# A change to a kernel

A Trainium2 kernel in raw Bass. Each change is traced through the code before it is run; then its result is given, and at the end why.

## The inputs

From the reference program:

~~~python
D_MODEL = 1024
BATCH = 1
SEQ = 256
DEPTH = 2
DEC_BATCH = 8
DEC_SEQ = 4
PAST_LEN = 2048
PAGE_SIZE = 128
GLA_HEADS = 4
GLA_DK = 64
GLA_DV = 128
GLA_RANK = 16
GLA_TAU = 16.0
GLA_CHUNK = 64
GMLP_GROUPS = 4
GMLP_WIDTH = 512
GMLP_CHUNK = 128
CONV_WIDTH = 512
CONV_K = 31
SWA_HEADS = 8
SWA_KV_HEADS = 2
SWA_GROUP = SWA_HEADS // SWA_KV_HEADS
SWA_HEAD_DIM = 64
WINDOW = 128
ROPE_DIM = SWA_HEAD_DIM // 4
ROPE_THETA = 500000.0
N_BRANCH = 4
BRANCH_WIDTH = 512
FFN_HIDDEN = ((8 * D_MODEL // 3 + 255) // 256) * 256
IN_SPLITS = (GLA_HEADS * GLA_DK, GLA_HEADS * GLA_DK, GLA_HEADS * GLA_DV, GLA_HEADS * GLA_DV, GLA_RANK,
             GMLP_WIDTH, GMLP_WIDTH, CONV_WIDTH, CONV_WIDTH,
             SWA_HEADS * SWA_HEAD_DIM, SWA_KV_HEADS * SWA_HEAD_DIM, SWA_KV_HEADS * SWA_HEAD_DIM)
IN_COLS = sum(IN_SPLITS)
NORM_EPS = 1e-6
LN_EPS = 1e-5
kernel_name = "hybrid_gla_gmlp_conv_swa_step"
~~~

The reference program's inputs, by name, type and shape:

~~~text
x_prompt: float32 [1, 256, 1024]
x_sample: float32 [8, 4, 1024]
state_gla: float32 [2, 8, 4, 64, 128]
state_conv: float32 [2, 8, 30, 512]
cache_swa_k: float32 [2, 8, 128, 2, 64]
cache_swa_v: float32 [2, 8, 128, 2, 64]
norm1_g: float32 [2, 1024]
w_in: float32 [2, 1024, 4368]
b_in: float32 [2, 4368]
w_alpha2: float32 [2, 16, 256]
b_alpha: float32 [2, 256]
gla_norm_g: float32 [2, 128]
gmlp_ln_g: float32 [2, 512]
gmlp_ln_b: float32 [2, 512]
w_spatial: float32 [2, 4, 128, 128]
b_spatial: float32 [2, 4, 128]
conv_w: float32 [2, 31, 512]
conv_b: float32 [2, 512]
conv_ln_g: float32 [2, 512]
conv_ln_b: float32 [2, 512]
q_norm_g: float32 [2, 64]
k_norm_g: float32 [2, 64]
sinks: float32 [2, 8]
w_gate: float32 [2, 1024, 4096]
b_gate: float32 [2, 4096]
w_branch: float32 [2, 4, 512, 1024]
w_out: float32 [2, 1024, 1024]
norm2_g: float32 [2, 1024]
w_gate_up: float32 [2, 1024, 5632]
w_down: float32 [2, 2816, 1024]
~~~

## The kernel

This version passes the check below. Parts that the changes do not touch are left out, as marked.

~~~python
import math
from contextlib import ExitStack
import concourse.bass as bass
import numpy as np
from concourse import mybir
DEPTH, D_MODEL, SEQ, DEC_B, DEC_T, PAST = 2, 1024, 256, 8, 4, 2048
WIN, HD, CONV_K, CONV_W = 128, 64, 31, 512
FFN = 2816
IN_COLS = 4368
P = 128
TS = DEC_B * DEC_T
T = SEQ + TS
KC = D_MODEL // P
HC = FFN // P
NSEG = SEQ // 64
# ... lines 16 to 18 left out
C_A, C_G, D_Q, D_K, D_V, A_Q, A_K, A_V, A_R, B_U, B_V = 0, 4, 8, 12, 13, 14, 16, 18, 22, 26, 30
NZ = 34
# ... lines 21 to 25 left out
G0 = Z0 + NZ
# ... lines 27 to 56 left out
for _name, _n in (("eps6", 1), ("eps5", 1), ("heads", TS), ("of_head", P), ("ident", P), ("upper", P), ("band", 2 * P),
                  ("new", 2 * (P + TS)), ("seg", T), ("cos", T), ("sin", T),
                  ("gla", 64), ("gla_s", TS), ("of_b", 4 * DEC_B), ("of_4", 2), ("rep", TS), ("spread", P)):
    CONST_AT[_name] = _cols
    _cols += _n
CONSTS = _cols
# ... lines 63 to 77 stand in the diff
UNSCALED = 5
X_SPLIT = KC - 1
FIRST_CONSTS = CONST_AT["heads"]
# ... lines 81 to 86 stand in the diff
def bank_of(t):
    return t % 2 if t < TB else (t - TB) % 4
def turn_of(t):
    return t // 2 if t < TB else (t - TB) // 4 + (TB // 2 if bank_of(t) < 2 else 0)
def trunk_program(nc, dram):
# ... lines 92 to 94 left out
    with ctx:
# ... lines 96 to 101 left out
        zg = nc.alloc_sbuf_tensor_at("zg", [P, NZ + 4 * KC, T], f32, offset=over_at)
# ... lines 103 to 114 left out
        work = sb("work", [6144])
# ... lines 116 to 121 left out
        w_a2 = sb("w_a2", [2 * P])
# ... lines 123 to 133 left out
        lr = sb("lr", [T])
# ... lines 135 to 137 left out
        ps = ctx.enter_context(nc.psum_tensor("ps", [P, 8, 512], f32))
        def p(name, i=0, n=1):
            at = PARAM_AT[name] + i
            return prm[:, at:at + n]
        def c(name, n=None, i=0):
            at = CONST_AT[name] + i
            return cst[:, at:at + (n or P)]
# ... lines 145 to 147 left out
        sq5 = work[:, 0:5 * T].rearrange("p (c t) -> p c t", t=T)
        r5 = work[:, 5 * T:10 * T].rearrange("p (c t) -> p c t", t=T)
        prob = work[:, 0:3072]
        prob_t = work[:, 3072:6144]
        prob0 = prob[:, 0:1024].rearrange("p (h k) -> p h k", k=P)
        prob1 = prob[:, 1024:3072].rearrange("p (h k) -> p h k", k=2 * P)
        prob0_t = prob_t[:, 0:1024].rearrange("p (h k) -> p h k", k=P)
# ... lines 155 to 167 stand in the diff
        k_tok = work[:, 2816:3328].rearrange("p (a n) -> p a n", a=2)
        k_tok_s = work[:, 3328:3584]
        att_s = work[:, 3584:3712].rearrange("p (h i) -> p h i", h=4)
# ... lines 171 to 173 left out
        old_out = work[:, 2048:2304]
# ... lines 175 to 202 left out
        dve_link, act_link = sem("dve_link"), sem("act_link")
        x_in = [sem(f"x_in{i}") for i in range(4)]
        raw0_in, hi_half, lo_half = sem("raw0_in"), sem("hi_half"), sem("lo_half")
        const_in, prm_in, w_lr_in, small_in, hist_in, kv_in, state_in = (
            sem(n) for n in ("const_in", "prm_in", "w_lr_in", "small_in", "hist_in", "kv_in", "state_in"))
# ... lines 208 to 210 left out
        def E(name):
            if name not in ev:
                ev[name] = sem(name)
            return ev[name]
        def steps_of(place):
            def at(step):
                while place[0] < STEP[step]:
                    yield
# ... lines 219 to 243 left out
        def _(sp):
            def row(name, i):
                return dram[name][i:i + 1].rearrange("a p n -> (a p) n")
            def load(src, g, units):
                slot = g % RING
                if g >= RING:
                    wait_lo(sp, g - RING)
                sp.dma_start(raw[:, slot, 0:units * UNIT], src).then_inc(raw_in[slot], 16)
            def params(l):
                sp.dma_start(prm[:, :], row("params", l)).then_inc(prm_in, 16)
# ... lines 254 to 256 left out
            def small_loads(l, i):
                if i == 0:
                    sp.dma_start(w_lr[:, :, :], row("w_lr", l).rearrange("p (c n) -> p c n", n=32)).then_inc(w_lr_in, 16)
# ... lines 260 to 263 left out
                elif i == 2:
                    sp.dma_start(w_a2[:, :], row("w_a2", l)).then_inc(small_in, 16)
                    sp.dma_start(w_sp[:, :, :], row("w_sp", l).rearrange("p (g t) -> p g t", g=4)).then_inc(small_in, 16)
                    sp.dma_start(b_sp[:, :, :], row("b_sp", l).rearrange("p (g t) -> p g t", g=4)).then_inc(small_in, 16)
                elif i == 3:
                    sp.dma_start(k_hist, row("k_hist", l)).then_inc(kv_in, 16)
                elif i == 4:
                    sp.dma_start(kv[:, 1024:2048], row("v_hist", l)).then_inc(kv_in, 16)
# ... lines 272 to 281 left out
            for l in range(DEPTH):
                g0 = l * BLOCKS
                for b in range(NZ):
# ... lines 285 to 288 left out
                    if b in (24, 30):
                        old, new = ("cache_k", "k_sample") if b == 24 else ("cache_v", "v_sample")
                        sp.dma_start(dram[new][l:l + 1].rearrange("a b t n -> (a b) t n")[:, 0:WIN - DEC_T, :],
                                     dram[old][l:l + 1].rearrange("a b t n -> (a b) t n")[:, DEC_T:WIN, :])\
                            .then_inc(cached, 16)
                def value_rows(q):
                    for j in range(4):
# ... lines 296 to 307 stand in the diff
                    load(row("w_out", l * KC + b), g0 + O0 + b, 8)
                sp.wait_ge(E("gv_done"), 4 * (l + 1))
                sp.dma_start(row("gmlp_v", l).rearrange("p (c t) -> p c t", c=4), z[:, B_V:B_V + 4, SEQ:T]).then_inc(stored, 16)
                sp.wait_ge(E("state_done"), l + 1)
                sp.dma_start(row("gla_prompt", l), state[:, :, :].rearrange("p a v -> p (a v)")).then_inc(stored, 16)
                sp.wait_ge(E("state_s_done"), l + 1)
                sp.dma_start(row("gla_sample", l), kv[:, :]).then_inc(stored, 16)
                sp.wait_ge(E("conv_h"), l + 1)
                sp.dma_start(row("conv_prompt", l).rearrange("p (c t) -> p c t", c=4), hist_p[:, :, SEQ:SEQ + HIST]).then_inc(stored, 16)
                sp.dma_start(row("conv_sample", l), hist_s[:, :, :, :].rearrange("p c b t -> p (c b t)")).then_inc(stored, 16)
                sp.wait_ge(E("qk_done"), l + 1)
                sp.dma_start(row("k_prompt", l), z[:, D_K, WIN:SEQ]).then_inc(stored, 16)
                sp.wait_ge(E("qk_sq"), l + 1)
                sp.dma_start(row("v_prompt", l), z[:, D_V, WIN:SEQ]).then_inc(stored, 16)
# ... lines 322 to 342 left out
        def _(pe):
# ... lines 344 to 363 left out
            def mixers(l, l1):
# ... lines 365 to 376 left out
                for k in range(KC):
                    part = slice(32 * (k % 4), 32 * (k % 4) + 32)
                    mm = pe.matmul(ps[part, 6, 0:T], w_lr[:, k, :], sq[:, k, :], start=k < 4, stop=k >= 4)
                mm.then_inc(E("lr_sums"), 1)
# ... lines 381 to 398 stand in the diff
                pe.transpose(ps[0:TS, 6, 3 * P:4 * P], z[:, D_K, SEQ:T], c("ident")).then_inc(E("tok_turned"), 1)
                for j in range(4):
                    for kvh in range(2):
                        r = slice(64 * kvh, 64 * kvh + 64)
# ... lines 403 to 405 left out
                for half in range(2):
                    if half:
# ... lines 408 to 410 left out
                        for b in range(DEC_B):
                            g = slice(TS * (b % 4), TS * (b % 4) + TS)
                            col = (b // 4) * (P + TS)
                            pe.matmul(ps[g, 6, col:col + P], q_smp[:, b, :], k_hist[:, b * P:(b + 1) * P], start=True, stop=True)
                        for b in range(DEC_B):
                            g = slice(TS * (b % 4), TS * (b % 4) + TS)
                            col = (b // 4) * (P + TS) + P
                            mm = pe.matmul(ps[g, 6, col:col + TS], q_smp[:, b, :], z[:, D_K, SEQ:T], start=True, stop=True)
                        mm.then_inc(E("smp_scores"), 1)
# ... lines 420 to 427 left out
                yield from at("probs_s_turned")
                pe.wait_ge(E("probs_s"), l1)
                for h in range(2):
                    pe.transpose(ps[:, 6, h * P:(h + 1) * P], prob_s[:, h, 0:P], c("ident"))
# ... lines 432 to 444 stand in the diff
                for kvh in range(2):
                    r = slice(64 * kvh, 64 * kvh + 64)
# ... lines 447 to 449 left out
                for b in range(DEC_B):
                    for kvh in range(2):
                        r = slice(64 * kvh, 64 * kvh + 64)
                        at_b = 32 * (b % 4) + 16 * kvh
                        mm = pe.matmul(out[r, b], v_hist[:, b, r],
                                       prob_st[:, b // 4, at_b:at_b + 16].rearrange("p (j t) -> p j t", j=4),
                                       start=False, stop=b == DEC_B - 1, skip_group_check=True)
                mm.then_inc(E("smp_pv"), 1)
# ... lines 458 to 464 stand in the diff
                for turn in range(9):
                    for q in range(4):
                        keys = [(0, k) for k in range(q + 1)] + [(1, k) for k in range(q, q + 5)]
                        if turn >= len(keys):
                            continue
                        rows = slice(TS * q, TS * q + TS)
# ... lines 471 to 481 left out
                mm.then_inc(E("prompt_pv"), 1)
                yield from at("v_turn")
                pe.wait_ge(E("smp_od"), l1)
# ... lines 485 to 488 left out
                pe.wait_ge(E("prompt_od"), l1)
# ... lines 490 to 494 left out
                pe.wait_ge(E("v_copied"), l1)
                pe.wait_ge(E("k_neg_done"), l1)
                for hp in range(2):
                    for ch in range(0, NSEG, 2):
                        for par in range(2):
                            r = slice(64 * par, 64 * par + 64)
                            for odd in range(2):
                                tok = slice((ch + odd) * 64, (ch + odd) * 64 + 64)
                                col = (hp * 2 + ch // 2) * 64
# ... lines 504 to 510 left out
                mm.then_inc(E("att_in"), 1)
                yield from at("k_turn")
                pe.wait_ge(E("k_last_done"), l1)
# ... lines 514 to 524 left out
                pe.wait_ge(E("k_copied"), l1)
                for h in range(4):
                    for a in range(2):
# ... lines 528 to 542 stand in the diff
                    out = ps[:, 2 + ch // 2, :].rearrange("p (h i) -> p h i", h=4)
                    for k in range(2):
                        mm = pe.matmul(out[:, 2 * k:2 * k + 2, 64 * (ch % 2):64 * (ch % 2) + 64], state[:, k, :],
# ... lines 546 to 557 stand in the diff
                yield from at("smp_old")
                pe.wait_ge(state_in, l1 * 16)
                pe.wait_ge(E("q_own_done"), l1)
# ... lines 561 to 566 left out
                mm.then_inc(E("smp_old"), 1)
                yield from at("smp_out")
                pe.wait_ge(E("old_out"), l1)
# ... lines 570 to 575 left out
                mm.then_inc(E("smp_out"), 1)
# ... lines 577 to 599 left out
                for i in range(2):
                    for k in range(2):
                        for j in range(4):
                            r = slice(TS * j, TS * j + TS)
                            for par in range(2):
                                o, at_h = slice(64 * par, 64 * par + 64), k * P + 64 * par
                                h = 2 * k + par
                                col = (2 * i + k) * P
# ... lines 608 to 641 left out
            for l in range(DEPTH):
# ... lines 643 to 678 left out
                for t in range(4 * KC):
                    wait_lo(pe, g0 + G0 + t)
# ... lines 681 to 762 left out
        def _(act):
# ... lines 764 to 766 left out
            def link(ins, l):
                ins.then_inc(act_link, 1)
                chain[0] += 1
                act.wait_ge(act_link, chain[0])
# ... lines 771 to 780 left out
            def drain_gate(l, t):
                wait_block(act, l, G0 + t)
                act.activation(gate[:, t, :], ps[:, t % 2, 0:T], ACT.Identity, bias=p("b_gate", t)).then_inc(bank_free[t % 2], 1)
            def logs():
                act.preload_act_table_set("natural_log_exp_and_others")
            def rstd(l, out, sums, n, eps, event):
                for o, v in zip(out, sums):
                    ins = act.activation(o, v, ACT.Ln, scale=1.0 / n, bias=c(eps, 1)[0:o.shape[0]])
                link(ins, l)
                for o in out:
                    ins = act.activation(o, o, ACT.Exp, scale=-0.5)
                ins.then_inc(E(event), 1)
# ... lines 793 to 797 left out
            def conv_out(l, half):
                act.wait_ge(E("conv_sums"), 2 * l + half + 1)
                if half == 0:
                    act.wait_ge(E("conv_samples"), l + 1)
                    for k in range(4):
                        act.activation(z[:, C_A + k, SEQ:T], z[:, C_A + k, SEQ:T], ACT.Identity, bias=p("conv_b", k))
                for i in range(2):
                    k = 2 * half + i
                    ins = act.activation(z[:, C_A + k, 0:SEQ], ps[:, 7, i * SEQ:(i + 1) * SEQ], ACT.Identity, bias=p("conv_b", k))
                ins.then_inc(E("conv_out"), 1)
            def mixers(l, l1):
# ... lines 809 to 824 left out
                for t in (D_V - 1, D_V):
                    wait_drained(act, l, TZ + t)
                act.activation(sq5, z[:, D_Q:D_Q + 5, :], ACT.Square).then_inc(E("qk_sq"), 1)
# ... lines 828 to 834 stand in the diff
                act.activation(vs[0:TS, :, :].rearrange("p a n -> p (a n)"), ps[0:TS, 6, 2 * P:4 * P], ACT.Copy)\
                    .then_inc(E("tok_copied"), 1)
                for kvh in range(2):
                    r = slice(64 * kvh, 64 * kvh + 64)
# ... lines 839 to 841 left out
                for blk, src, sums in ((0, prob0, "exp0"), (1, prob1, "exp1")):
                    if blk:
# ... lines 844 to 848 left out
                        act.activation(small[:, 2, 16:18], small[:, 2, 16:18], ACT.Exp).then_inc(E("exp_s"), 1)
# ... lines 850 to 856 left out
                    ins = act.activation(small[:, 2, 8 * blk:8 * blk + 8], small[:, 2, 8 * blk:8 * blk + 8], ACT.Exp)
                    ins.then_inc(E(sums), 1)
                yield from at("probs_s_copied")
                act.wait_ge(E("probs_s_turned"), l1)
# ... lines 861 to 870 stand in the diff
                    .then_inc(E("smp_od"), 1)
                act.dma_start(kv[:, :], dram["state"][l:l + 1].rearrange("a p n -> (a p) n")).then_inc(state_in, 16)
                yield from at("prompt_od")
                act.wait_ge(E("prompt_pv"), l1)
                for blk in range(2):
                    ins = act.activation(
# ... lines 877 to 899 stand in the diff
                act.activation(v_heads, ps[:, 3, 2 * P:3 * P], ACT.Copy)
                act.activation(k_tok_s, ps[:, 3, 0:2 * P], ACT.Copy).then_inc(E("k_copied"), 1)
                yield from at("gelu")
                for t in (NZ - 2, NZ - 1):
# ... lines 904 to 907 left out
                act.wait_ge(E("smp_old"), l1)
                act.activation(old_out, ps[:, 6, 0:2 * P], ACT.Copy).then_inc(E("old_out"), 1)
# ... lines 910 to 912 left out
                for a in range(2):
                    act.wait_ge(E("chunk_out"), l * NSEG + 2 * a + 2)
                    act.activation(gla_o[:, :, a * P:(a + 1) * P], ps[:, 2 + a, :].rearrange("p (h i) -> p h i", h=4), ACT.Copy)
                act.wait_ge(E("smp_out"), l1)
# ... lines 917 to 927 left out
                act.activation(gla_rs, gla_rs, ACT.Exp, scale=-0.5).then_inc(E("gla_rstd"), 1)
                act.activation(rs_m[:, :], rs_m[:, :], ACT.Exp, scale=-0.5).then_inc(E("cv_rstd"), 1)
                yield from at("r_silu")
                act.activation(z[:, A_R:A_R + 4, :], z[:, A_R:A_R + 4, :], ACT.Silu).then_inc(E("r_silu"), 1)
                yield from at("c_silu")
                act.wait_ge(E("cv_scaled"), l1)
                for k in range(4):
                    ins = act.activation(z[:, C_A + k, :], z[:, C_A + k, :], ACT.Silu, scale=p("conv_g", k),
                                         bias=p("conv_lb", k))
# ... lines 937 to 952 left out
                for k in range(4):
                    act.wait_ge(E("gm_scaled"), 4 * l + k + 1)
                    act.activation(z[:, B_V + k, :], z[:, B_V + k, :], ACT.Identity, scale=p("gmlp_g", k),
                                   bias=p("gmlp_b", k)).then_inc(E("gv_done"), 1)
# ... lines 957 to 969 left out
            def normed_part(which, k):
                act.activation(x_hi[:, k, :], x[:, k, :], ACT.Copy, scale=p(f"norm{which}", k)).then_inc(xh_done, 1)
            def xn_part(l, k):
# ... lines 973 to 976 left out
                act.activation(x_hi[:, k, :], sq[:, k, :], ACT.Copy, scale=p("norm1", k)).then_inc(xh_done, 1)
# ... lines 978 to 1000 left out
            for l in range(DEPTH):
# ... lines 1002 to 1019 left out
                for t in range(4 * KC):
                    if t == 0:
                        drain_z(l, NZ - 1)
# ... lines 1023 to 1087 left out
        def _(dve):
# ... lines 1089 to 1091 left out
            def link(ins, l):
                ins.then_inc(dve_link, 1)
                chain[0] += 1
                dve.wait_ge(dve_link, chain[0])
# ... lines 1096 to 1101 left out
            def merged_part(l, k):
                dve.wait_ge(xh_done, x_part_at(l, MG + k))
                dve.tensor_tensor(m_lo[:, k, :], gate[:, k, :], m_hi[:, k, :].bitcast(f32), ALU.subtract).then_inc(xl_done, 1)
            def branch_input(l, k, src):
                hi, lo = branch_part(k)
                dve.wait_ge(xh_done, x_part_at(l, BR + k))
                dve.tensor_tensor(lo, src, hi.bitcast(f32), ALU.subtract).then_inc(xl_done, 1)
            def normed_part(count, which, k):
                dve.wait_ge(xh_done, count)
                dve.scalar_tensor_tensor(out=x_lo[:, k, :], in0=x[:, k, :], scalar=p(f"norm{which}", k),
                                         in1=x_hi[:, k, :].bitcast(f32), op0=ALU.mult, op1=ALU.subtract).then_inc(xl_done, 1)
            def parts_of(src, event):
                link(dve.tensor_copy(part_hi, src), 0)
                dve.tensor_tensor(part_lo, src, part_hi.bitcast(f32), ALU.subtract).then_inc(E(event), 1)
# ... lines 1116 to 1125 left out
            def conv(l, l1):
# ... lines 1127 to 1133 left out
                for k in range(4):
                    ins = dve.scalar_tensor_tensor(out=hist_s[:, k, :, HIST:EXT],
# ... lines 1136 to 1154 left out
                before = [0, 0]
                for half in range(2):
                    if half:
# ... lines 1158 to 1163 stand in the diff
                            src = hist_p[:, k, tap:tap + SEQ]
                            acc = ps[:, 7, i * SEQ:(i + 1) * SEQ]
                            w = p("conv_w", k * CONV_K + tap)
                            if tap:
                                dve.wait_ge(dve_link, before[i])
                                ins = dve.scalar_tensor_tensor(out=acc, in0=src, scalar=w, in1=acc, op0=ALU.mult, op1=ALU.add)
# ... lines 1170 to 1185 left out
            def layer_norm(l, l1, tile, mean_bank, squared, name):
# ... lines 1187 to 1190 left out
                dve.scalar_tensor_tensor(out=t4, in0=bcast(ps[:, mean_bank, 0:T], 4), scalar=-1.0 / 512, in1=t4,
                                         op0=ALU.mult, op1=ALU.add).then_inc(E(f"{name}_centred"), 1)
# ... lines 1193 to 1213 left out
            def mixers(l, l1, conv_steps):
                dve.wait_ge(const_in, 16)
                yield
# ... lines 1217 to 1223 stand in the diff
                link(dve.stream_shuffle(r5, z[:, D_Q:D_Q + 5, :], TURN), l)
# ... lines 1225 to 1230 stand in the diff
                                         scalar=HD ** -0.5, in1=bcast(c("band", P, P), 8), op0=ALU.mult, op1=ALU.add)\
                    .then_inc(E("prob0_in"), 1)
                dve.wait_ge(E("prob0_in"), l1)
                link(dve.tensor_reduce(small[:, 0, 0:8], prob0, AX.X, ALU.max), l)
                softmax_in(l, l1, slice(0, 8), "shift0")
                yield
                dve.wait_ge(E("smp_scores"), l1)
# ... lines 1238 to 1243 left out
                for half in range(2):
                    dve.wait_ge(E("scores1"), 2 * l + half + 1)
                    ins = dve.scalar_tensor_tensor(
# ... lines 1247 to 1253 left out
                dve.wait_ge(E("exp0"), l1)
                softmax_out(l, l1, slice(0, 8), prob0, "probs0")
                dve.wait_ge(E("probs0"), l1)
                dve.transpose(prob0_t, prob0).then_inc(E("probs0_turned"), 1)
                yield
                dve.wait_ge(E("exp_s"), l1)
                softmax_out(l, l1, slice(16, 18), prob_s, "probs_s")
                yield
                dve.wait_ge(E("exp1"), l1)
                softmax_out(l, l1, slice(8, 16), prob1, "probs1")
                dve.wait_ge(E("probs1"), l1)
# ... lines 1265 to 1288 stand in the diff
                    dve.scalar_tensor_tensor(out=qz[r, par:4:2, :], in0=z[r, A_Q:A_Q + 2, :], scalar=64 ** -0.5, in1=e_pos[r, :, :],
                                             op0=ALU.mult, op1=ALU.mult)
                dve.wait_ge(E("e_neg_done"), l1)
# ... lines 1292 to 1299 stand in the diff
                    for odd in range(2):
                        r = slice(64 * odd, 64 * odd + 64)
                        for hp in range(2):
                            dve.tensor_tensor(attz[r, 2 * hp + par, :, 64 * odd:64 * odd + 64],
                                              ps[r, 4 + par, hp * P:(hp + 1) * P].rearrange("p (a i) -> p a i", a=2),
                                              c("gla", 64)[r].unsqueeze(1).to_broadcast([64, 2, 64]), ALU.mult)
                    for h in (par, 2 + par):
                        r = slice(TS * h, TS * h + TS)
                        ins = dve.tensor_tensor(att_s[r, h, :], ps[r, 4 + par, 256:256 + TS], c("gla_s", TS)[r], ALU.mult)
                ins.then_inc(E("att_done"), 1)
                dve.wait_ge(E("k_copied"), l1)
# ... lines 1311 to 1313 left out
                link(dve.memset(q_own, 0.0), l)
                for k in range(2):
                    ins = dve.tensor_copy(q_own[:, k, :, 8 * k:8 * k + 8].rearrange("p b (h t) -> p h b t", h=2),
                                          qz[:, 2 * k:2 * k + 2, SEQ:T].rearrange("p h (b t) -> p h b t", t=DEC_T))
# ... lines 1318 to 1324 stand in the diff
                        ins = dve.tensor_copy(state[:, :, :].rearrange("p a v -> p (a v)"), ps[:, 4, 0:2 * P])
                    else:
# ... lines 1327 to 1333 stand in the diff
                    yield
                for _ in conv_steps:
                    pass
                dve.wait_ge(E("conv_out"), 2 * l + 2)
# ... lines 1338 to 1340 left out
                dve.nop().then_inc(E("state_step"), 1)
                dve.wait_ge(E("smp_old"), l1)
                last = e_pos[:, :, SEQ:T].rearrange("p a (b t) -> p b a t", t=DEC_T)[:, :, :, DEC_T - 1:DEC_T]
                for k in range(2):
                    ins = dve.tensor_tensor(s_smp[:, :, k, :], s_smp[:, :, k, :], last[:, :, k, :].to_broadcast([P, DEC_B, P]), ALU.mult)
# ... lines 1346 to 1349 left out
                for h in range(0, 4, 2):
                    ins = dve.scalar_tensor_tensor(out=g_tmp[:, h:h + 2, :], in0=gla_o[:, h:h + 2, :], scalar=p("gla_g"),
# ... lines 1352 to 1355 left out
                dve.tensor_tensor(z[:, A_R:A_R + 4, :], z[:, A_R:A_R + 4, :], g_tmp, ALU.mult).then_inc(E("a_out"), 1)
# ... lines 1357 to 1362 left out
                dve.tensor_tensor(new, new, ps[:, 2:6, :].rearrange("p j (i n) -> p i j n", i=2), ALU.add).then_inc(E("smp_added"), 1)
# ... lines 1364 to 1367 left out
            def gmlp(l, l1):
# ... lines 1369 to 1386 left out
                dve.wait_ge(small_in, l1 * 48)
                for a in range(2):
                    ins = dve.tensor_tensor(g_tmp[:, :, a * P:(a + 1) * P], ps[:, 4 + a, :].rearrange("p (g t) -> p g t", g=4), b_sp[:, :, :], ALU.add)
                for g in range(4):
                    ins = dve.tensor_tensor(g_tmp[:, g, SEQ:T].rearrange("p (b t) -> p b t", t=DEC_T),
# ... lines 1392 to 1417 left out
            for n in (4, 2, 1):
                ins = dve.tensor_tensor(sq[:, 0:n, :], sq[:, 0:n, :], sq[:, n:2 * n, :], ALU.add)
# ... lines 1420 to 1426 left out
            for l in range(DEPTH):
# ... lines 1428 to 1441 left out
                for k in range(KC):
                    dve.wait_ge(xh_done, x_part_at(l, XN + k))
                    dve.scalar_tensor_tensor(out=x_lo[:, k, :], in0=sq[:, k, :], scalar=p("norm1", k),
                                             in1=x_hi[:, k, :].bitcast(f32), op0=ALU.mult, op1=ALU.subtract).then_inc(xl_done, 1)
# ... lines 1446 to 1451 left out
                dve.tensor_scalar(lr[:, :], ps[:, 6, 0:T], p("b_lr"), None, ALU.add).then_inc(E("lr_ready"), 1)
# ... lines 1453 to 1489 left out
                for t in range(KC):
                    wait_block(dve, l, O0 + t)
                    dve.tensor_tensor(x[:, t, :], ps[:, t % 4, 0:T], x[:, t, :], ALU.add).then_inc(bank_free[t % 4], 1)
# ... lines 1493 to 1518 left out
                for t in range(KC):
# ... lines 1520 to 1522 left out
                    dve.tensor_tensor(x[:, t, :], ps[:, t % 4, 0:T], x[:, t, :], ALU.add).then_inc(bank_free[t % 4], 1)
# ... lines 1524 to 1528 left out
        def _(pool):
            def add_squares(n):
                for k in range(1, KC):
# ... lines 1532 to 1534 left out
                    pool.tensor_tensor(sq[:, 0, :], sq[:, 0, :], sq[:, k, :], ALU.add).then_inc(squares, 1)
            pool.wait_ge(raw0_in, 32)
            pool.wait_ge(x_in[3], 16)
            for i in range(KC - X_SPLIT):
# ... lines 1539 to 1543 left out
                pool.tensor_tensor(x_lo[:, k, :], sq[:, k, :], x_hi[:, k, :].bitcast(f32), ALU.subtract).then_inc(E("x_pool"), 1)
# ... lines 1545 to 1576 left out
def constants():
# ... lines 1578 to 1610 left out
    rows, group = np.arange(P) % TS, np.arange(P) // TS
# ... lines 1612 to 1617 left out
def kernel(**inputs):
# ... lines 1619 to 1621 left out
    L = DEPTH
# ... lines 1623 to 1627 left out
    heads = np.arange(8).reshape(2, 4).T.reshape(-1)
# ... lines 1629 to 1654 left out
    w_a2 = np.zeros((L, 4, 32, 2 * P), np.float32)
    w_a2[:, :, 0:16] = a["w_alpha2"][:, None]
    w_a2 = w_a2.reshape(L, P, 2 * P)
# ... lines 1658 to 1703 left out
~~~

## The check

Each version is built for the chip and then run in the instruction-level simulator with its race detector on. The run must end, and the outputs must be finite and agree with the reference within bounds. A version can fail by a data race, a semaphore race, a deadlock, NaN or inf, wrong values, a read of memory that it has not written, or a refusal by the build. The simulator fills memory that was never written with NaN and refuses most reads of bytes that still belong to an earlier tile.

## Change 1, to the kernel above

~~~diff
--- before.py
+++ after.py
@@ -63,15 +63,15 @@
 STEP = dict(
     chunk1=44, chunk2=45, chunk3=46, gla_spread=53, n1_sums=0, n1_rstd=0, n1_sums0=3, n1_rstd0=3, c_gate0=12,
     lr_sums=8, c_gate=8, qk_sq=14, qk_sums=14, qk_rstd=3, qk_turned=15, scores0=25, tok_copied=27, scores1=9,
-    exp0=20, exp1=25, prompt_pv=26, prompt_od=25, smp_scores=27, conv0=35,
-    conv1=48, exp_s=33, probs_s_turned=35, probs_s_copied=32, smp_pv=36, smp_od=36, decay_in=24, decay_log=22,
-    v_copied=40, decay_exp=35, att_in=41, k_copied=43, gelu=46, chunks=43, smp_old=33, old_out=44, smp_out=47,
+    exp0=20, exp1=30, prompt_pv=36, prompt_od=37, smp_scores=27, conv0=40,
+    conv1=48, exp_s=29, probs_s_turned=32, probs_s_copied=33, smp_pv=26, smp_od=36, decay_in=24, decay_y=16, decay_log=17,
+    v_copied=38, decay_exp=35, att_in=39, k_copied=43, gelu=46, chunks=43, smp_old=33, old_out=44, smp_out=47,
     gla_o=37, cv_mean=49, cv_sq=50, smp_update0=57, smp_update1=58, gla_sums=52, gla_rstd=52, cv_var=39, r_silu=54,
     c_silu=56, a_parts=51, gates0=60, gm_mean=60, gm_sq=61, gm_var=63, gv_done=64, gv_turned=65, gv_copied=68,
     mixed=68, gates1=62, gates2=63, gates3=72, gm_add=1, gm_centre=6, gm_add2=0, gm_scale=2, w_bd=3, b_out=68,
     in1=66, in2=66, in3=73, v_turn=37, k_turn=42)
-CONV_RUNS = (8, 1, 0, 2, 5, 2, 0, 2, 4, 1, 12, 3, 4, 3, 1, 4, 6, 5, 2, 4, 9, 10, 8, 9, 10, 7, 3, 8, 2, 0, 3, 5,
-             2, 0, 5, 1, 0, 11, 2, 4, 2, 3, 6, 5, 0, 6, 7, 4, 13, 0, 11, 13, 7, 3)
+CONV_RUNS = (8, 1, 0, 0, 0, 6, 2, 0, 4, 4, 3, 0, 6, 6, 3, 4, 11, 5, 2, 4, 9, 10, 8, 9, 10, 7, 3, 8, 2, 0, 0, 3,
+             5, 2, 0, 5, 4, 3, 0, 2, 6, 3, 4, 8, 0, 6, 7, 4, 13, 0, 11, 13, 7, 3)
 STORES_PER_LAYER = 9
 ORDER = (0, 3, 2, 1)
 FIRST = SLOT // 2
@@ -81,6 +81,7 @@
 WARM_UP = 27
 CONSTS_AT = 6
 GLA_BANKS = (2, 3, 6, 7)
+QUARTER = T // 4
 TURN = [(p + 8) % 16 if p < 16 else p for p in range(32)]
 BRANCH_IN = ((A_R, "a_out"), (D_Q, "prompt_od"), (C_A, "c_out"), (B_U, "b_out"))
 SPLIT_STEPS = {"in1": 1, "in2": 2, "in3": 3}
@@ -155,13 +156,14 @@
         prob1_t = prob_t[:, 1024:3072].rearrange("p (h k) -> p h k", k=2 * P)
         v_rows = zg[:, NZ + 4 * KC - 4:NZ + 4 * KC, :].rearrange("p a t -> p (a t)")[:, 0:1024]\
             .rearrange("p (c n) -> p c n", n=P)
-        decay_y = zg[:, NZ + 3 * KC:NZ + 3 * KC + 2, :]
+        decays = zg[:, NZ + 3 * KC:NZ + 3 * KC + 2, :]
+        to_last = zg[:, NZ + 3 * KC + 2:NZ + 3 * KC + 4, :]
         c_free = zg[:, C_G:C_G + 4, :].rearrange("p a t -> p (a t)")
         prob_s = c_free[:, 0:2 * (P + TS)].rearrange("p (h k) -> p h k", h=2)
         prob_st = c_free[:, 320:320 + 2 * P].rearrange("p (h r) -> p h r", h=2)
         prob_nt = c_free[:, 576:576 + 2 * P].rearrange("p (h r) -> p h r", h=2)
         gl = work[:, 0:2304].rearrange("p (a c t) -> p a c t", a=4, t=T)
-        bcum, e_pos, k_neg, e_last = gl[:, 0], gl[:, 1], gl[:, 2], gl[:, 3]
+        e_pos, k_neg = gl[:, 1], gl[:, 2]
         v_tok = zg[:, C_G:C_G + 4, :].rearrange("p a t -> p (a t)")[:, 0:1024]\
             .rearrange("p (a n) -> p a n", a=2)
         v_tok_s = work[:, 2304:2816]
@@ -296,12 +298,12 @@
                         sp.dma_start(v_rows[TS * q:TS * q + TS].rearrange("p (a j) n -> p a j n", j=4)[:, :, j, :],
                                      vt[TS * j:TS * j + TS, :, :]).then_inc(E("v_rows_in"), 16)
                 for b in range(4 * KC):
-                    load(row("w_gate", l * 4 * KC + b), g0 + G0 + b, 8)
                     if b == 0:
                         sp.wait_ge(E("tok_copied"), l + 1)
                     if b < 2:
                         value_rows(2 * b)
                         value_rows(2 * b + 1)
+                    load(row("w_gate", l * 4 * KC + b), g0 + G0 + b, 8)
                 for b in range(2 * KC):
                     load(row("w_branch", l * 2 * KC + b), g0 + BR0 + b, 8)
                 for b in range(KC):
@@ -381,18 +383,30 @@
                 yield from at("qk_sums")
                 pe.wait_ge(E("qk_sq"), l1)
                 pe.wait_ge(E("lr_ready"), l1)
-                for k in range(5):
-                    r = slice(TS * (k % 4), TS * (k % 4) + TS)
-                    mm = pe.matmul(ps[r, 2 + k // 4, 0:T], c("heads", TS), sq5[:, k, :], start=True, stop=True)
+                for k in range(4):
+                    r = slice(TS * k, TS * k + TS)
+                    pe.matmul(ps[r, 2, 0:T], c("heads", TS), sq5[:, k, :], start=True, stop=True)
+                for q in range(4):
+                    r = slice(TS * q, TS * q + TS)
+                    mm = pe.matmul(ps[r, 3, 0:QUARTER], c("heads", TS), sq5[:, 4, q * QUARTER:(q + 1) * QUARTER],
+                                   start=True, stop=True)
                 mm.then_inc(E("qk_sums"), 1)
                 yield from at("qk_turned")
+                pe.wait_ge(small_in, l1 * 48)
+                for k in range(2):
+                    mm = pe.matmul(ps[:, 6 + k, 0:T], w_a2[:, k * P:(k + 1) * P], lr[:, :], start=True, stop=True)
+                mm.then_inc(E("decay_in"), 1)
                 pe.wait_ge(E("qk_rstd"), l1)
-                for k in range(5):
-                    r = slice(TS * (k % 4), TS * (k % 4) + TS)
-                    mm = pe.matmul(ps[:, 2 + k, 0:T], c("of_head")[r], r5[r, k // 4, :], start=True, stop=True)
+                for k in range(4):
+                    r = slice(TS * k, TS * k + TS)
+                    pe.matmul(ps[:, 2 + k, 0:T], c("of_head")[r], r5[r, 0, :], start=True, stop=True)
+                for q in range(4):
+                    r = slice(TS * q, TS * q + TS)
+                    mm = pe.matmul(ps[:, 2 + q, T:T + QUARTER], c("of_head")[r], r5[r, 1, 0:QUARTER], start=True, stop=True)
                 mm.then_inc(E("qk_sums"), 1)
                 yield from at("scores0")
                 pe.wait_ge(E("qk_done"), l1)
+                pe.wait_ge(E("decay_y"), l1)
                 for k in range(2):
                     pe.transpose(ps[:, 6, k * P:(k + 1) * P], z[:, D_V, k * P:(k + 1) * P], c("ident"))
                 pe.transpose(ps[0:TS, 6, 2 * P:3 * P], z[:, D_V, SEQ:T], c("ident"))
@@ -432,13 +446,6 @@
                 for h in range(2):
                     mm = pe.transpose(ps[0:TS, 6, 2 * P + h * P:3 * P + h * P], prob_s[:, h, P:P + TS], c("ident"))
                 mm.then_inc(E("probs_s_turned"), 1)
-                yield from at("decay_in")
-                pe.wait_ge(E("shift1"), l1)
-                pe.wait_ge(E("lr_ready"), l1)
-                pe.wait_ge(small_in, l1 * 48)
-                for k in range(2):
-                    mm = pe.matmul(ps[:, 2 + k, 0:T], w_a2[:, k * P:(k + 1) * P], lr[:, :], start=True, stop=True)
-                mm.then_inc(E("decay_in"), 1)
                 yield from at("smp_pv")
                 pe.wait_ge(E("probs_s_copied"), l1)
                 out = ps[:, 6, 0:P].rearrange("p (j b t) -> p b j t", j=4, b=DEC_B)
@@ -458,7 +465,6 @@
                 yield from at("prompt_pv")
                 pe.wait_ge(E("probs0_turned"), l1)
                 pe.wait_ge(E("probs1_turned"), l1)
-                pe.wait_ge(E("decay_y"), l1)
                 pe.wait_ge(E("v_rows_in"), l1 * 256)
                 heads0 = prob0_t.rearrange("p (v j) k -> p v j k", v=2)
                 heads1 = prob1_t.rearrange("p (i v u) k -> p v i u k", v=2, u=2)
@@ -528,15 +534,16 @@
                         mm = pe.matmul(ps[:, 2 + a, h * P:(h + 1) * P], v_tok[:, a, h * P:(h + 1) * P], attz[:, h, a, :],
                                        start=h == 0, stop=False, skip_group_check=True)
                 mm.then_inc(E("chunk_out"), 1)
-                def updates(a):
-                    for k in range(2):
-                        for odd in range(2):
-                            rows = slice(64 * odd, 64 * odd + 64)
-                            for par in range(2):
-                                o, at_h = slice(64 * par, 64 * par + 64), k * P + 64 * par
-                                h = 2 * k + par
-                                mm = pe.matmul(ps[o, 4 + odd, k * P:(k + 1) * P], k_tok[rows, a, at_h:at_h + 64],
-                                               v_tok[rows, a, h * P:(h + 1) * P], start=True, stop=True)
+                def updates():
+                    for a in range(2):
+                        for k in range(2):
+                            for odd in range(2):
+                                rows = slice(64 * odd, 64 * odd + 64)
+                                for par in range(2):
+                                    o, at_h = slice(64 * par, 64 * par + 64), k * P + 64 * par
+                                    h, col = 2 * k + par, (2 * a + k) * P
+                                    mm = pe.matmul(ps[o, 4 + odd, col:col + P], k_tok[rows, a, at_h:at_h + 64],
+                                                   v_tok[rows, a, h * P:(h + 1) * P], start=True, stop=True)
                     mm.then_inc(E("update"), 1)
                 def from_state(ch):
                     pe.wait_ge(E("state_step"), l * NSEG + ch)
@@ -546,12 +553,10 @@
                                        qz[:, 2 * k:2 * k + 2, ch * 64:ch * 64 + 64], start=False, stop=True,
                                        skip_group_check=True)
                     mm.then_inc(E("chunk_out"), 1)
-                updates(0)
+                updates()
                 yield from at("chunk1")
                 from_state(1)
                 yield from at("chunk2")
-                pe.wait_ge(E("state_step"), l * NSEG + 2)
-                updates(1)
                 from_state(2)
                 yield from at("chunk3")
                 from_state(3)
@@ -828,7 +833,17 @@
                 yield from at("qk_rstd")
                 logs()
                 act.wait_ge(E("qk_sums"), 2 * l + 1)
-                rstd(l, [r5[:, 0, :], r5[0:TS, 1, :]], [ps[:, 2, 0:T], ps[0:TS, 3, 0:T]], HD, "eps6", "qk_rstd")
+                rstd(l, [r5[:, 0, :], r5[:, 1, 0:QUARTER]], [ps[:, 2, 0:T], ps[:, 3, 0:QUARTER]], HD, "eps6", "qk_rstd")
+                yield from at("decay_y")
+                act.wait_ge(E("decay_in"), l1)
+                for k in range(2):
+                    ins = act.activation(decays[:, k, :], ps[:, 6 + k, 0:T], ACT.Identity, bias=p("b_alpha", k))
+                ins.then_inc(E("decay_y"), 1)
+                yield from at("decay_log")
+                act.wait_ge(E("decay_y"), l1)
+                link(act.activation(to_last, decays, ACT.Abs), l)
+                link(act.activation(to_last, to_last, ACT.Exp, scale=-1.0), l)
+                act.activation(to_last, to_last, ACT.Ln, bias=1.0).then_inc(E("decay_log"), 1)
                 yield from at("tok_copied")
                 act.wait_ge(E("tok_turned"), l1)
                 act.activation(vt[:, :, :].rearrange("p a n -> p (a n)"), ps[:, 6, 0:2 * P], ACT.Copy)
@@ -861,10 +876,14 @@
                 act.activation(c_free[:, 320:576], ps[:, 6, 0:2 * P], ACT.Copy)
                 act.activation(c_free[0:TS, 576:832], ps[0:TS, 6, 2 * P:4 * P], ACT.Copy)\
                     .then_inc(E("probs_s_copied"), 1)
-                act.wait_ge(E("decay_in"), l1)
-                for k in range(2):
-                    ins = act.activation(decay_y[:, k, :], ps[:, 2 + k, 0:T], ACT.Identity, bias=p("b_alpha", k))
-                ins.then_inc(E("decay_y"), 1)
+                yield from at("decay_exp")
+                act.wait_ge(E("decay_sum"), l1)
+                act.wait_ge(E("probs0_turned"), l1)
+                act.wait_ge(E("probs1_turned"), l1)
+                act.activation(e_pos, decays, ACT.Exp, scale=1.0 / 16).then_inc(E("e_pos_done"), 1)
+                act.activation(k_neg, decays, ACT.Exp, scale=-1.0 / 16).then_inc(E("e_neg_done"), 1)
+                act.wait_ge(E("last_diff"), l1)
+                act.activation(to_last, to_last, ACT.Exp, scale=1.0 / 16).then_inc(E("e_last_done"), 1)
                 yield from at("smp_od")
                 act.wait_ge(E("smp_pv"), l1)
                 act.activation(z[:, D_Q:D_Q + 4, SEQ:T], ps[:, 6, 0:P].rearrange("p (j q) -> p j q", j=4), ACT.Copy)\
@@ -877,23 +896,12 @@
                         z[:, D_Q:D_Q + 4, blk * P:(blk + 1) * P].rearrange("p j (q n) -> p q j n", q=4),
                         ps[:, 2:6, blk * P:(blk + 1) * P].rearrange("p q (j n) -> p q j n", j=4), ACT.Copy)
                 ins.then_inc(E("prompt_od"), 1)
-                yield from at("conv0")
-                conv_out(l, 0)
-                yield from at("decay_log")
-                act.wait_ge(E("decay_y"), l1)
-                link(act.activation(e_pos, decay_y, ACT.Abs), l)
-                link(act.activation(e_pos, e_pos, ACT.Exp, scale=-1.0), l)
-                act.activation(e_pos, e_pos, ACT.Ln, bias=1.0).then_inc(E("decay_log"), 1)
                 yield from at("v_copied")
                 act.wait_ge(E("v_turned"), l1)
                 act.activation(v_tok, ps[:, 4:6, :], ACT.Copy)
                 act.activation(v_tok_s, ps[:, 6, :], ACT.Copy).then_inc(E("v_copied"), 1)
-                yield from at("decay_exp")
-                act.wait_ge(E("decay_sum"), l1)
-                act.activation(e_pos, bcum, ACT.Exp, scale=1.0 / 16).then_inc(E("e_pos_done"), 1)
-                act.activation(k_neg, bcum, ACT.Exp, scale=-1.0 / 16).then_inc(E("e_neg_done"), 1)
-                act.wait_ge(E("last_diff"), l1)
-                act.activation(e_last, e_last, ACT.Exp, scale=1.0 / 16).then_inc(E("e_last_done"), 1)
+                yield from at("conv0")
+                conv_out(l, 0)
                 yield from at("k_copied")
                 act.wait_ge(E("k_turned"), l1)
                 act.activation(k_tok, ps[:, 2, :].rearrange("p (a n) -> p a n", a=2), ACT.Copy)
@@ -1158,6 +1166,7 @@
                         dve.wait_ge(E("conv_out"), 2 * l + 1)
                     else:
                         dve.wait_ge(E("n1_rstd"), l1)
+                        dve.wait_ge(E("decay_y"), l1)
                     for tap in range(CONV_K):
                         for i in range(2):
                             k = 2 * half + i
@@ -1217,7 +1226,8 @@
                 dve.wait_ge(E("qk_sums"), 2 * l + 2)
                 dve.scalar_tensor_tensor(out=z[:, D_Q:D_Q + 4, :], in0=z[:, D_Q:D_Q + 4, :], scalar=p("q_g"), in1=ps[:, 2:6, 0:T],
                                          op0=ALU.mult, op1=ALU.mult)
-                dve.scalar_tensor_tensor(out=z[:, D_K, :], in0=z[:, D_K, :], scalar=p("k_g"), in1=ps[:, 6, 0:T],
+                keys = z[:, D_K, :].rearrange("p (q n) -> p q n", q=4)
+                dve.scalar_tensor_tensor(out=keys, in0=keys, scalar=p("k_g"), in1=ps[:, 2:6, T:T + QUARTER],
                                          op0=ALU.mult, op1=ALU.mult).then_inc(E("qk_normed"), 1)
                 yield
                 dve.wait_ge(E("qk_normed"), l1)
@@ -1225,6 +1235,20 @@
                 link(dve.tensor_tensor(r5, r5, bcast(c("sin", T), 5), ALU.mult), l)
                 link(dve.tensor_tensor(z[:, D_Q:D_Q + 5, :], z[:, D_Q:D_Q + 5, :], bcast(c("cos", T), 5), ALU.mult), l)
                 dve.tensor_tensor(z[:, D_Q:D_Q + 5, :], z[:, D_Q:D_Q + 5, :], r5, ALU.add).then_inc(E("qk_done"), 1)
+                yield
+                dve.wait_ge(E("decay_log"), l1)
+                link(dve.scalar_tensor_tensor(out=to_last, in0=decays, scalar=0.0, in1=to_last, op0=ALU.min,
+                                              op1=ALU.subtract), l)
+                for k in range(2):
+                    ins = dve.tensor_tensor_scan(decays[:, k, :], c("seg", T), to_last[:, k, :], 0.0, ALU.mult, ALU.add)
+                ins.then_inc(E("decay_sum"), 1)
+                dve.wait_ge(E("decay_sum"), l1)
+                for k in range(2):
+                    v, w = to_last[:, k, 0:SEQ].rearrange("p (n i) -> p n i", i=64), decays[:, k, 0:SEQ].rearrange("p (n i) -> p n i", i=64)
+                    dve.tensor_tensor(v, w[:, :, 63:64].to_broadcast([P, NSEG, 64]), w, ALU.subtract)
+                    v, w = to_last[:, k, SEQ:T].rearrange("p (n i) -> p n i", i=DEC_T), decays[:, k, SEQ:T].rearrange("p (n i) -> p n i", i=DEC_T)
+                    ins = dve.tensor_tensor(v, w[:, :, DEC_T - 1:DEC_T].to_broadcast([P, DEC_B, DEC_T]), w, ALU.subtract)
+                ins.then_inc(E("last_diff"), 1)
                 yield
                 dve.wait_ge(E("scores0"), l1)
                 dve.scalar_tensor_tensor(out=prob0, in0=ps[:, 2:4, :].rearrange("p a (h k) -> p (a h) k", k=P),
@@ -1265,24 +1289,8 @@
                 dve.transpose(prob1_t, prob1).then_inc(E("probs1_turned"), 1)
                 yield
                 yield
-                for t in (A_R + 2, A_R + 3):
+                for t in (A_K, A_K + 1):
                     wait_drained(dve, l, TZ + t)
-                dve.wait_ge(E("decay_y"), l1)
-                link(dve.tensor_scalar(bcum, decay_y, 0.0, None, ALU.min), l)
-                dve.wait_ge(E("decay_log"), l1)
-                link(dve.tensor_tensor(bcum, bcum, e_pos, ALU.subtract), l)
-                for k in range(2):
-                    ins = dve.tensor_tensor_scan(e_last[:, k, :], c("seg", T), bcum[:, k, :], 0.0, ALU.mult, ALU.add)
-                link(ins, l)
-                dve.tensor_copy(bcum, e_last).then_inc(E("decay_sum"), 1)
-                dve.wait_ge(E("decay_sum"), l1)
-                for k in range(2):
-                    v, w = e_last[:, k, 0:SEQ].rearrange("p (n i) -> p n i", i=64), bcum[:, k, 0:SEQ].rearrange("p (n i) -> p n i", i=64)
-                    dve.tensor_tensor(v, w[:, :, 63:64].to_broadcast([P, NSEG, 64]), w, ALU.subtract)
-                    v, w = e_last[:, k, SEQ:T].rearrange("p (n i) -> p n i", i=DEC_T), bcum[:, k, SEQ:T].rearrange("p (n i) -> p n i", i=DEC_T)
-                    ins = dve.tensor_tensor(v, w[:, :, DEC_T - 1:DEC_T].to_broadcast([P, DEC_B, DEC_T]), w, ALU.subtract)
-                ins.then_inc(E("last_diff"), 1)
-                yield
                 dve.wait_ge(E("e_pos_done"), l1)
                 for par in range(2):
                     r = slice(64 * par, 64 * par + 64)
@@ -1292,8 +1300,9 @@
                 dve.tensor_tensor(k_neg, z[:, A_K:A_K + 2, :], k_neg, ALU.mult).then_inc(E("k_neg_done"), 1)
                 dve.wait_ge(E("e_last_done"), l1)
                 dve.wait_ge(E("k_neg_done"), l1)
-                dve.tensor_tensor(z[:, A_K:A_K + 2, :], z[:, A_K:A_K + 2, :], e_last, ALU.mult).then_inc(E("k_last_done"), 1)
-                yield
+                dve.tensor_tensor(z[:, A_K:A_K + 2, :], z[:, A_K:A_K + 2, :], to_last, ALU.mult).then_inc(E("k_last_done"), 1)
+                yield
+                dve.wait_ge(E("prompt_pv"), l1)
                 link(dve.memset(att_s, 0.0), l)
                 dve.wait_ge(E("att_in"), l1)
                 for par in range(2):
@@ -1318,7 +1327,8 @@
                 ins.then_inc(E("q_own_done"), 1)
                 yield
                 for ch in range(NSEG):
-                    dve.wait_ge(E("update"), l * 2 + ch // 2 + 1)
+                    at_ch = 2 * P * (ch // 2)
+                    dve.wait_ge(E("update"), l + 1)
                     if ch >= 1:
                         dve.wait_ge(E("chunk_out"), l * NSEG + ch + 1)
                     if ch == 0:
@@ -1327,7 +1337,8 @@
                         for k in range(2):
                             ins = dve.scalar_tensor_tensor(out=state[:, k, :], in0=state[:, k, :],
                                                            scalar=e_pos[:, k, ch * 64 + 63:ch * 64 + 64],
-                                                           in1=ps[:, 4 + ch % 2, k * P:(k + 1) * P], op0=ALU.mult, op1=ALU.add)
+                                                           in1=ps[:, 4 + ch % 2, at_ch + k * P:at_ch + (k + 1) * P],
+                                                           op0=ALU.mult, op1=ALU.add)
                     ins.then_inc(E("state_done") if ch == NSEG - 1 else E("state_step"), 1)
                     if ch < NSEG - 1:
                         dve.wait_ge(E("state_step"), l * NSEG + ch + 1)
~~~

### Trace

1. Hunks in order.
 - STEP and CONV_RUNS: engine interleaving only. `QUARTER` = 288//4 = 72.
 - Buffers: `decay_y` becomes `decays` (zg slots 58, 59), `to_last` takes slots 60, 61, and `bcum` and `e_last` disappear.
 - SP: `value_rows` moves before the w_gate load.
 - PE: key sums are split into four quarters in bank 3. `decay_in` moves to `qk_turned` in banks 6 and 7. Key rstd goes to banks 2..5, columns 288:360. `scores0` waits `decay_y`, and `prompt_pv` drops that wait. `updates` becomes one call with one increment.
 - ACT: `rstd` covers [128,72]. `decay_y` and `decay_log` come early, `decay_exp` comes before `smp_od`, and `conv_out(l,0)` comes after `v_copied`.
 - DVE: conv waits `decay_y`, keys are viewed as 4x72, the decay sum comes early, drain waits become A_K, att_s waits `prompt_pv`, and `update` is waited as l+1.

2. Key sums. `ps[r, 3, 0:QUARTER]` takes `sq5[:, 4, q*72:(q+1)*72]`. For q=0 this is tokens 0:72 in partitions 0:32; for q=3 it is tokens 216:288 in partitions 96:128. All 128 partitions of bank 3, columns 0:72, are therefore written before `rstd` reads `ps[:, 3, 0:QUARTER]`. The output `r5[:, 1, 0:72]` is what PE reads per group. `of_head[r]` was already used with groups 1..3, so its rows exist there. Same heads, same meaning.

3. Could row tiles collide in one bank? The first loop writes bank 2+k from rows 32k, columns 0:288. The second writes bank 2+q from rows 32q, columns 288:360. Each bank has one row tile only, and 360 is below 512. Each matmul is a complete group, so clearing bits in the bank spoils nothing; the Trainium skill's PSUM page says bits are cleared, not data. DVE reads `ps[:, 2:6, 288:360]` as [128,4,72] against keys split `(q n)`, n=72. Quarter q meets bank 2+q, with one PSUM tensor input. Correct.

4. `decay_in` in banks 6 and 7 at PE step 15. Bank 6 held the lr sums. DVE reads them before `lr_ready`, and PE waited on `lr_ready` at `qk_sums`, so `lr` is written too. Bank 7: conv's old wait on `n1_rstd` suggests norm sums lie there. ACT emits those reads before `qk_sq`, on which PE waited. ScalarE is strict FIFO by the skill. Layer 1 also follows layer 0's `conv_out`, since the mixers finish only after `dve.wait_ge(E("conv_out"), 2 * l + 2)`.

5. The reverse direction. ACT reads banks 6 and 7 for `decay_y`. PE's next write into bank 6 is at `scores0`, behind `pe.wait_ge(E("decay_y"), l1)`. DVE's first tap in bank 7 comes after `dve.wait_ge(E("decay_y"), l1)` in half 0. Half 1 follows it. Closed.

6. Can that conv wait hang? DVE blocks for `decay_y`, which needs PE's `decay_in`, which needs `small_in` at 48*l1, `lr_ready` (DVE, before the mixers) and `qk_sq` (ACT). None needs later DVE work. PE's `qk_rstd` wait comes after `decay_in` is incremented, and ACT runs `qk_rstd` before `decay_y`. Where `small_loads(l, 2)` is issued in the z loop is left out; step 15 against the earlier 24 makes this a remaining risk that the printed lines do not decide.

7. Decay arithmetic. ACT: `decays` = y; `to_last` = ln(1+exp(-|y|)), with links between. DVE after `decay_log`: `to_last` = min(y,0) - `to_last`, linked. The scan writes `decays` from `to_last`. y is last read by the linked subtraction, and ACT's Abs is behind `decay_log`. After `decay_sum`, `to_last` becomes last minus cumulative, overwriting only what the scan has finished reading. This equals the old chain without its copy.

8. ACT `decay_exp`. It waits on `decay_sum`, then writes e_pos (work 576:1152) and k_neg (1152:1728). Those lie in `prob` (0:3072). Is `prob` still needed? Its readers are the two transposes, and both `probs0_turned` and `probs1_turned` are waited on. PE's `prompt_pv` reads `prob_t`, from 3072, which is not touched. `last_diff` guards the in-place exponent of `to_last`.

9. DVE now runs before `prompt_od`. Which writes could reach `prob_t`? att_s at 3584:3712 does, and has the new `dve.wait_ge(E("prompt_pv"), l1)` ahead of its memset. qz's address is left out. The mixers write only half of its partitions per head, and PE uses all 128 in `from_state`; no memset of it stands between the transposes and that write, so it must keep its zeros outside `work`. The same reading applies to attz. k_tok comes from ACT after `k_turned`, later in PE order than `prompt_pv`.

10. Gate slots. Slots 58..61 are gate blocks 24..27, which ACT drains around steps 58..61. The last read of `to_last` is `k_last_done`. PE waits on that before k_turn, and ACT waits on `k_turned` at 43. `decays` is last read by ACT itself, after DVE's `last_diff`. v_rows starts at 62, so there is no overlap with 60, 61. What else shares the zg range before step 16 is left out.

11. Drain wait: A_K and A_K+1 are tiles 16 and 17, one per drain bank. They cover A_Q (14, 15) as well, in tile order.

12. Removed waits. `shift1` guarded banks 2 and 3 for the old decay matmuls, which are gone. `prompt_pv` still waits for both turned events, and these follow DVE's reads of the scores. `smp_pv` in bank 6 keeps `probs_s_copied`.

13. `updates()`: `mm.then_inc` is at the level of `for a`, so there is one increment per layer: 1, then 2. DVE waits on l+1: 1, then 2. Column (2a+k)*128: a=1, k=1 gives 384:512. DVE ch=3: `at_ch`=256, bank 5, k=1 gives 384:512. ch=0 copies bank 4, 0:256. Row half `odd` fixes the bank, so row tiles stay apart. Bank 4/5 attention scores are consumed before attz can be multiplied. State overwrites stay behind chunk_out: ch=1 waits 2, ch=3 waits 4.

14. Conv half 1 waits on `conv_out`, now after `v_copied` and at step 40. Does DVE reach it before `k_neg_done`, on which PE stops at 39? In layer 0 the run sums are 8, 9, 9, 9, 9, 15, 17, 17, 21, 25, 28, 28, 34, 40, 43, 47, 58, 63. Half 0 has 62 taps, two to a step after three earlier steps, so half 1 begins in run 14. `k_neg_done` follows about the eleventh yield, plus the few that gaps may hold. `v_copied` itself needs only PE and ACT work already released. No cycle appears.

15. SP: before the w_gate load it waits on `tok_copied`, which needs PE near step 25 and ACT near 27. All 34 z blocks are issued by then. `v_rows_in` still gets 16 DMAs of 16, i.e. 256 per layer. Closed.

16. Weighing. No fault is found. The riskiest new access is ACT writing e_pos and k_neg over `prob` before `prompt_pv`, closed by `act.wait_ge(E("probs1_turned"), l1)`. Bank 7 handed from PE to ACT to DVE is closed by DVE's `decay_y` wait. The residue is unseen placement: the issue point of `small_loads`, and the overlay of zg. The forecast is a pass.

Verdict before the run: it passes the check (chance of passing: 80 in 100).

### Result

The version passed the check.

## Why change 1 passed

A near version failed with a data race:

~~~text
RaceCondition: Single-core race (core 0)
WRITE(work) without proper synchronization with prior op READ(work) which is PE instruction #1002, but this WRITE is only synchronized with PE instructions through #952.
Prior Instruction I-1907 :  PE Matmult out=[dt.float32@ps_set+263168:[[4096, 64], [1, 128]]] in=[dt.float32@work_set+3584:[[6144, 32], [128, 4], [1, 32]], dt.float32@zg_49_set+17920:[[19008, 32], [1, 64]]] start_tensor_calc=True stop_tensor_calc=True tile_size=(32, 64) tile_position=(0, 64) 
Current Instruction I-12077 : DVE Memset out=[dt.float32@work_set+3584:[[6144, 128], [1, 128]]] mode=Const constant=0  update:S[dve_link]++1
~~~

From that version to this one:

~~~diff
--- before.py
+++ after.py
@@ -1303,4 +1303,5 @@
                 dve.tensor_tensor(z[:, A_K:A_K + 2, :], z[:, A_K:A_K + 2, :], to_last, ALU.mult).then_inc(E("k_last_done"), 1)
                 yield
+                dve.wait_ge(E("prompt_pv"), l1)
                 link(dve.memset(att_s, 0.0), l)
                 dve.wait_ge(E("att_in"), l1)
~~~

The easiest place to break was `att_s`, `work[:, 3584:3712]`, which lies inside `prob_t`, `work[:, 3072:6144]`. The `prompt_pv` matmuls read `prob_t`.

Before the change, DVE reached the memset only after `e_pos_done`. ACT issued that increment in `decay_exp`, later in its queue than `act.wait_ge(E("prompt_pv"), l1)` under `prompt_od`. That ordered the memset transitively. The change puts `decay_exp` ahead of `smp_od` and `prompt_od`, so `e_pos_done`, `e_neg_done` and `e_last_done` no longer imply `prompt_pv`. ACT's own early writes, `e_pos` and `k_neg`, end at column 1728 and miss `prob_t`.

The added `dve.wait_ge(E("prompt_pv"), l1)` before `link(dve.memset(att_s, 0.0), l)` restores the order. The near version lacks only this line. Its message names a PE Matmult reading `work` from 3584 in four runs of 32 columns, 128 apart. That is the second half of `prob0_t`, the `v=1` heads. The DVE Memset writes 128 columns from 3584, so columns 3584:3616 are shared. It was synchronised with PE only through #952, while the reader is #1002.

The rule comes from the code's overlay and the race message: reuse of aliased bytes by another engine needs a wait that covers their last reader.

The trace in hindsight. The forecast was right. Step 9 decided it: it places `att_s` at 3584:3712 inside `prob_t` and quotes the added wait. Step 16 ranks another overlay, `e_pos` and `k_neg` over `prob`, as riskiest; the near run shows the `att_s` one breaking.

Step 10 says that `decays` is "last read by ACT itself, after DVE's `last_diff`": all three ACT reads of `decays`, the `Abs` in `decay_log` and the two exponents in `decay_exp`, stand before `act.wait_ge(E("last_diff"), l1)`, and what puts the two exponents after it is their place behind the waits on `probs0_turned` and `probs1_turned`, which DVE increments later in its queue than `last_diff`.

Step 14 is false where it says that `v_copied` needs only PE and ACT work: in ACT's queue it stands behind the waits of `decay_exp` on `decay_sum`, `probs0_turned`, `probs1_turned` and `last_diff`, all DVE events. Step 6 compares with "the earlier 24", but the old `decay_in` stood behind `yield from at("probs_s_turned")`, step 35, so 24 was not where it ran.

Steps 4, 6, 9, 10, 11 and 14 rest partly on left-out lines: the users of banks 6 and 7, the place of `small_loads`, the address of `qz`, the other users of the zg slots, the drain order and some yields. The pass settles these for the simulator only; no run on a chip is shown.

To carry over. When a producer's work is moved earlier in its engine's queue, list every wait on its events that also covered an older reader through queue order, and check that each write over bytes aliased with that reader still stands behind a wait that covers it.
